# A change to a kernel

A Trainium2 kernel in raw Bass. Each change is traced through the code before it is run; then its result is given, and at the end why.

## The inputs

From the reference program:

~~~python
D_MODEL = 1024
BATCH = 1
SEQ = 512
DEPTH = 2
CHUNK = 64
N_META = 16
PAD_FRONT = 128 - N_META
Q_BLOCK = 128
NORM_EPS = 1e-6
NEG_INF = -1e30
A_HEADS = 8
A_DIM = 64
IDX_HEADS = 8
IDX_DIM = 64
IDX_SCALE = (IDX_DIM ** -0.5) * (IDX_HEADS ** -0.5)
TOPK_MAX = 256
B_HEADS = 4
B_DK = 64
B_DV = 128
GLA_GATE_RANK = 16
GLA_TAU = 16.0
C_HEADS = 4
C_DK = 64
C_DV = 128
ROPE_BASE = 10000.0
D_HEADS = 8
D_DIM = 64
REL_BUCKETS = 32
REL_MAX_DIST = 128
SPLIT_AB = (A_HEADS * A_DIM, A_HEADS * A_DIM, A_HEADS * A_DIM, A_HEADS * A_DIM,
            IDX_HEADS * IDX_DIM, IDX_DIM, IDX_HEADS,
            B_HEADS * B_DK, B_HEADS * B_DK, B_HEADS * B_DV, B_HEADS * B_DV, GLA_GATE_RANK)
SPLIT_CD = (C_HEADS * C_DK, C_HEADS * C_DK, C_HEADS * C_DV, C_HEADS * C_DV,
            D_HEADS * D_DIM, D_HEADS * D_DIM, D_HEADS * D_DIM, D_HEADS * D_DIM)
W_AB = sum(SPLIT_AB)
W_CD = sum(SPLIT_CD)
MIX_AB = A_HEADS * A_DIM + B_HEADS * B_DV
N_EVEN = (DEPTH + 1) // 2
def setup_inputs(seed=0):
    out = dict(first_inputs(seed))
    for name, value in second_inputs(seed + 1).items():
        if name != "x":
            out[name + "_2"] = value
    return out
def setup_inputs(seed=0):
    import zlib
    import numpy as np
    out = dict(_drawn_inputs(seed))
    spreads = {}
    factors = {'rel_bias': 6.849,
     'a_q_a_norm_2': 8.0,
     'a_kv_a_norm_2': 6.006,
     'a_q_head_norm_2': 8.0,
     'a_k_head_norm_2': 8.0,
     'ffn2_norm_2': 8.0,
     'a_pool_scale_2': 7.666}
    for name, (base, spread) in spreads.items():
        noise = np.random.default_rng([zlib.crc32(name.encode()), seed]).standard_normal(out[name].shape)
        drawn = base * np.exp(spread * noise) if base else spread * noise
        out[name] = __import__('jax').numpy.asarray(drawn.astype(out[name].dtype))
    for name, factor in factors.items():
        out[name] = (out[name] * factor).astype(out[name].dtype)
    return out
~~~

## The kernel

This version passes the check below. Parts that the changes do not touch are left out, as marked.

~~~python
import numpy as np
import concourse.bass as bass
from concourse import mybir
from contextlib import ExitStack
F32 = mybir.dt.float32
F32R = mybir.dt.float32r
ALU = mybir.AluOpType
ACT = mybir.ActivationFunctionType
AX = mybir.AxisListType
P = 128
D = 1024
KT = D // P
SEQ = 512
META = 16
T = SEQ + META
PAD = P - META
CH = 64
NT = SEQ // P
DFF = 2816
FT = DFF // P
BC = 256
EPS = 1e-6
NEG = -1e30
TAKEN = -3e38
TOPK = 128
HEADS = 8
HD = 64
LH = 4
LV = 128
IDX_SCALE = (64 ** -0.5) * (8 ** -0.5)
MQK = 96
ROPE = 32
NFFN = 4
GROUPS = ((0, 8), (8, 8), (16, 6))
def token_tile(t):
    return (0, META) if t == 0 else (META + P * (t - 1), P)
def shape_constants():
    out = {}
    p = np.arange(P)
    out["ident"] = np.eye(P)
    out["flip"] = np.eye(P)[::-1]
    rot = np.zeros((P, P))
    for m in range(P):
        if m % HD < HD // 2:
            rot[m + HD // 2, m] = -1.0
        else:
            rot[m - HD // 2, m] = 1.0
    out["rot"] = rot
    half = HD // 2
    inv = (np.float32(10000.0) ** (-np.arange(half, dtype=np.float32) / np.float32(half))).astype(np.float32)
    pos = (np.arange(T) + PAD).astype(np.float32)
    ang = (pos[None, :] * inv[p % half][:, None]).astype(np.float32)
    out["cos"], out["sin"] = np.cos(ang.astype(np.float64)), np.sin(ang.astype(np.float64))
    s, c = p[:, None], p[None, :]
    same = (s // CH == c // CH) & (c >= s)
    lg = np.log(1.0 - 2.0 ** (-5.0 - np.arange(LH)))
    out["decay"] = np.concatenate([np.where(same, np.exp(lg[h] * np.maximum(c - s, 0)), 0.0) for h in range(LH)], 1)
    out["chunk_tri"] = np.concatenate([same * 1.0] * 2, 1)
    i = np.arange(CH)
    out["xi"] = np.concatenate([np.exp(lg[2 * q + p // HD][:, None] * (i + 1)[None, :]) for q in range(2)], 1)
    out["zeta"] = np.stack([np.exp(lg[h] * (CH - 1 - p % CH)) for h in range(LH)], 1)
    out["zeta_meta"] = np.stack([np.exp(lg[h] * (META - 1 - np.minimum(p, META - 1))) for h in range(LH)], 1)
    out["chunk_decay"] = np.stack([np.exp(lg[2 * q + p // HD] * CH) for q in range(2)], 1)
    out["suffix"] = -1.0 * (s >= c)
    out["minus_one"] = -np.ones((P, P))
    out["before"] = 1.0 * (s < c)
    out["not_before"] = np.where(s < c, 0.0, NEG)
    out["causal"] = np.concatenate([np.zeros((P, SEQ - P)), np.where(c <= s, 0.0, NEG)], 1)
    reset = np.ones(T)
    reset[[0] + list(range(META, T, CH))] = 0.0
    out["reset"] = np.broadcast_to(reset, (P, T))
    mpos = np.arange(SEQ, dtype=np.float32).reshape(NT, P)
    minv = (np.float32(10000.0) ** (-np.arange(0, ROPE, 2, dtype=np.float32) / np.float32(ROPE))).astype(np.float32)
    mang = (mpos[:, :, None] * minv).astype(np.float32).astype(np.float64)
    out["mcos"] = np.cos(mang).transpose(1, 0, 2).reshape(P, -1)
    out["msin"] = np.sin(mang).transpose(1, 0, 2).reshape(P, -1)
    cnt = np.stack([np.concatenate([w / np.minimum(np.arange(1, 17), w)]) for w in (2, 4, 8, 16)])
    out["pool_head"] = np.broadcast_to(cnt.reshape(-1), (P, 64))
    cd = ("rot", "cos", "sin", "decay", "xi", "zeta", "zeta_meta", "chunk_decay", "suffix", "before", "not_before")
    mla = ("causal", "mcos", "msin", "pool_head")
    where, packs = {}, [[], [], []]
    for n, a in out.items():
        i = 1 if n in cd else 2 if n in mla else 0
        where[n] = (i, sum(x.shape[1] for x in packs[i]), a.shape[1])
        packs[i].append(a)
    return where, [np.ascontiguousarray(np.concatenate(x, 1).astype(np.float32)) for x in packs]
BIAS_SPAN = T + P - 1
def bucket_constants():
    rel = np.arange(BIAS_SPAN) - (T - 1)
    n = -rel
    ret = np.where(n < 0, 16, 0)
    n = np.abs(n)
    nf = np.maximum(n, 1).astype(np.float32)
    large = 8 + (np.log(nf / np.float32(8)) / np.float32(np.log(16.0)) * np.float32(8)).astype(np.int32)
    b = ret + np.where(n < 8, n, np.minimum(large, 15))
    return (np.arange(32)[:, None] == b[None, :]).astype(np.float32)
CONST, CONST_DATA = shape_constants()
BUCKETS = bucket_constants()
ROWS = (("norm_g", 16), ("final_g", 8), ("ffn1_norm_2", 16), ("mix_norm_2", 16), ("ffn2_norm_2", 16),
        ("a_q_a_norm_2", 3), ("a_kv_a_norm_2", 2), ("a_pool_scale_2", 4), ("gla_gate_b", 2), ("c_conv_w_2", 24))
ROW_AT = {}
_n = 0
for _name, _rows in ROWS:
    ROW_AT[_name] = _n
    _n += _rows
NROWS = _n
class Block:
    def __init__(self, weight, rows, cols, evac, form="F"):
        self.weight, self.rows, self.cols, self.evac, self.form = weight, rows, cols, evac, form
        self.kts = rows[1] // P
def weight_plan():
    blocks, first = [], {}
    def add(name, weight, layer, row0, nrows, col0, ncols, evac, form="F"):
        first[name] = len(blocks)
        for c in range(col0, col0 + ncols, BC):
            w = min(BC, col0 + ncols - c)
            n = (NT + (form == "T1")) if form[0] == "T" else -(-w // P)
            blocks.append(Block((weight, layer), (row0, nrows), [(c, w, 0)], evac * n, form))
    add("iq", "w_in_ab", 0, 0, D, 2048, 512, "A")
    first["narrow"] = len(blocks)
    blocks.append(Block(("w_in_ab", 0), (0, D), [(2560, 64, 0), (2560, 64, 64), (4168, 16, 128), (4168, 16, 144), (2624, 8, 160)], "AA"))
    add("aq", "w_in_ab", 0, 0, D, 0, 512, "A")
    add("ak", "w_in_ab", 0, 0, D, 512, 512, "A")
    add("bq", "w_in_ab", 0, 0, D, 2632, 256, "A")
    add("bk", "w_in_ab", 0, 0, D, 2888, 256, "A")
    add("ag", "w_in_ab", 0, 0, D, 1536, 512, "A")
    add("bg", "w_in_ab", 0, 0, D, 3656, 512, "A")
    add("av", "w_in_ab", 0, 0, D, 1024, 512, "A", "T1")
    add("bv", "w_in_ab", 0, 0, D, 3144, 512, "A", "T1")
    add("out_ab", "w_out_ab", 0, 0, D, 0, D, "D")
    add("cq", "w_in_cd", 0, 0, D, 0, 256, "A")
    add("ck", "w_in_cd", 0, 0, D, 256, 256, "A")
    add("dq", "w_in_cd", 0, 0, D, 1536, 512, "A")
    add("dk", "w_in_cd", 0, 0, D, 2048, 512, "A")
    add("cg", "w_in_cd", 0, 0, D, 1024, 512, "A")
    add("dg", "w_in_cd", 0, 0, D, 3072, 512, "A")
    add("cv", "w_in_cd", 0, 0, D, 512, 512, "A", "T1")
    add("dv", "w_in_cd", 0, 0, D, 2560, 512, "A", "T1")
    add("out_cd", "w_out_cd", 0, 0, D, 0, D, "D")
    first["second"] = len(blocks)
    def ffn(n, which, layer):
        first[f"ffn{n}"] = len(blocks)
        for t0, nt in GROUPS:
            for q in range(nt // 2):
                c = (t0 + 2 * q) * P
                blocks.append(Block((f"ffn{which}_w_gate_2", layer), (0, D), [(c, BC, 0)], "AA"))
                blocks.append(Block((f"ffn{which}_w_up_2", layer), (0, D), [(c, BC, 0)], "DD"))
            for q in range(D // BC):
                blocks.append(Block((f"ffn{which}_w_down_2", layer), (t0 * P, nt * P), [(q * BC, BC, 0)], "DD"))
# ... lines 150 to 175 left out
BLOCKS, FIRST, UNITS = weight_plan()
def units_before(b):
    return BLOCKS[b].unit0 if b < len(BLOCKS) else len(UNITS)
def evacs_before(b, engine):
    return sum(e == engine for e, _ in UNITS[:units_before(b)])
def program(nc, inp, const_in, buckets_in, out, bias_line):
    ctx = ExitStack()
    levels = []
    def push(name, shape, dtype=F32):
        guard = nc.sbuf_tensor(name, shape, dtype)
        levels.append(guard)
        return guard.__enter__()
    def pop_to(n):
        while len(levels) > n:
            levels.pop().__exit__(None, None, None)
    sems = {}
    def S(name):
        if name not in sems:
            sems[name] = ctx.enter_context(nc.semaphore(name))
        return sems[name]
    ps = ctx.enter_context(nc.psum_tensor("ps", [P, 8, 512], F32))
    H = push("H", [P, KT, T])
# ... lines 198 to 200 left out
    K = [push("K0", [P, CONST_DATA[0].shape[1]]), None, None]
# ... lines 202 to 205 left out
    def const(name, c0=0, n=None, rows=P):
        pack, at, width = CONST[name]
        return K[pack][0:rows, at + c0:at + (width if n is None else c0 + n)]
    ident = const("ident")
    xt = push("xt", [P, NT, D])
    xm = push("xm", [META, D])
# ... lines 212 to 220 left out
    SCW = [META + P * (j + 1) for j in range(NT)]
    SCO = [sum(SCW[:j]) for j in range(NT)]
# ... lines 223 to 233 left out
    NH = push("NH", [P, KT, T], F32R)
    NL = push("NL", [P, KT, T], F32R)
# ... lines 236 to 247 left out
    MH = push("MH", [P, KT, T], F32R)
    ML = push("ML", [P, KT, T], F32R)
# ... lines 250 to 265 left out
    K[1] = push("K1", [P, CONST_DATA[1].shape[1]])
# ... lines 267 to 297 left out
    GH = push("GH", [P, KT, SEQ], F32R)
    GL = push("GL", [P, KT, SEQ], F32R)
    K[2] = push("K2", [P, CONST_DATA[2].shape[1]])
# ... lines 301 to 337 left out
        def __init__(self, src, n, gain_at, width, hi=None, lo=None, plain=None):
            self.src, self.n, self.gain_at, self.w, self.hi, self.lo, self.plain = src, n, gain_at, width, hi, lo, plain
# ... lines 340 to 365 left out
    def banks(b0, width, rows=P):
        return ps[0:rows, b0:b0 + 2, 0:width // 2]
    def halves(ap, width):
        return ap.rearrange("p (a b) -> p a b", a=2) if len(ap.shape) == 2 else ap
    RAWC = []
# ... lines 371 to 375 left out
    def load_block(sp, b):
        blk = BLOCKS[b]
        if b >= 2:
            sp.wait_ge(S("weights_low"), b - 1)
        w = inp[blk.weight[0]][blk.weight[1]]
        r0, nr = blk.rows
        for c0, n, to in blk.cols:
            src = w[r0:r0 + nr, c0:c0 + n].rearrange("(k p) c -> p k c", p=P)
            sp.dma_start(raw[:, b % 2, 0:blk.kts, to:to + n], src).then_inc(S(f"raw_ready_{b % 2}"), 16)
    def blk_cols(b):
        blk = BLOCKS[b]
        c0, n, to = blk.cols[-1]
        return to + n
    def split_high(act, b):
        if b >= len(BLOCKS):
            return
        act.wait_ge(S(f"raw_ready_{b % 2}"), RAWC[b])
        if b >= 2:
            act.wait_ge(S("unit_done"), units_before(b - 1))
        k, w = BLOCKS[b].kts, blk_cols(b)
        nc.scalar.activation(wh[:, b % 2, 0:k, 0:w], raw[:, b % 2, 0:k, 0:w], ACT.Copy).then_inc(S("weights_high"), 1)
    def split_low(pool, b):
        pool.wait_ge(S("weights_high"), b + 1)
        k, w = BLOCKS[b].kts, blk_cols(b)
        nc.gpsimd.tensor_tensor(wl[:, b % 2, 0:k, 0:w], raw[:, b % 2, 0:k, 0:w],
                                wh[:, b % 2, 0:k, 0:w].bitcast(F32), ALU.subtract).then_inc(S("weights_low"), 1)
    def wait_slot(pe, u, ring, fresh):
        if u - ring >= fresh:
            e, n = UNITS[u - ring]
            pe.wait_ge(S("evac_act" if e == "A" else "evac_dve"), n)
# ... lines 406 to 437 left out
    H_READY = {"cd": evacs_before(FIRST["out_ab"], "D"), "first": evacs_before(FIRST["out_cd"], "D"),
# ... lines 439 to 465 left out
    def norm_pe(pe, name):
        n = norms[name]
        i, m0 = tiles_before[name]
        pe.wait_ge(S("square_added"), m0 + n.n)
        w = n.w // 2
        for h in range(2):
            last = nc.tensor.matmul(ps[:, 4 + h, 0:w], const('minus_one'), rstd[:, h * w:(h + 1) * w], start=True, stop=True)
        last.then_inc(S("norm_summed"), 1)
    def norm_dve(dve, name):
# ... lines 475 to 485 left out
        def low(m):
            dve.wait_ge(S("norm_high"), n.low0 + m + 1)
            nc.vector.tensor_tensor(n.lo(m), tmp[:, m % 2, 0:n.w], n.hi(m).bitcast(F32), ALU.subtract).then_inc(S("norm_low"), 1)
# ... lines 489 to 499 left out
    def norm_ready(pe, name):
        m0 = norms[name].low0
        return lambda k: pe.wait_ge(S("norm_low"), m0 + k + 1)
    chain = {}
    def step(eng, ins):
        key = "dve_step" if eng is dve_e[0] else "act_step" if eng is act_e[0] else "pool_step"
        chain[key] = chain.get(key, 0) + 1
        ins.then_inc(S(key), 1)
        eng.wait_ge(S(key), chain[key])
    dve_e, act_e = [None], [None]
    def tri_const(kind):
        return (lambda p_: const("chunk_tri")) if kind == "gla" else (lambda p_: const("decay", 256 * p_, 256))
    class Lin:
        def __init__(self, tag, q_state, q_in, k_in, khf, kh, v, mask, decay, state, att, ob, stat, gate, tile0, center):
            self.tag, self.q_state, self.q_in, self.k_in, self.khf, self.kh = tag, q_state, q_in, k_in, khf, kh
            self.v, self.mask, self.decay, self.state, self.att, self.ob = v, mask, decay, state, att, ob
            self.stat, self.gate, self.tile0, self.center = stat, gate, tile0, center
    LSTEPS = [(t, p_) for t in range(NT + 1) for p_ in range(2)]
    def lin_pe(pe, L, ready):
        tg = L.tag
        ready(pe)
        for t in range(NT + 1):
# ... lines 522 to 524 left out
            for p_ in range(2):
                last = nc.tensor.transpose(ps[0:n, t % 2, p_ * P:(p_ + 1) * P], L.khf[:, p_, c0:c0 + n], ident)
            last.then_inc(S(tg + "_keys_turned"), 1)
        def mixed(t):
            c0, n = token_tile(t)
            pe.wait_ge(S(tg + "_normed"), t + 1)
            if t < 2:
                pe.wait_ge(S(tg + "_keys_out"), NT + 1)
            if t >= 2:
                pe.wait_ge(S(tg + "_gated"), t - 1)
            for q in range(4):
                last = nc.tensor.transpose(ps[:, t % 2, q * P:q * P + n], L.ob[0:n, t % 2, q * P:(q + 1) * P], ident[0:n, 0:n])
            last.then_inc(S(tg + "_turned"), 1)
        for i, (t, p_) in enumerate(LSTEPS):
# ... lines 539 to 542 left out
            for h in range(2):
                r = slice(h * HD, h * HD + HD)
                last = nc.tensor.matmul(ps[0:n, 2 + h, 0:n], L.k_in[r, p_, c0:c0 + n], L.q_in[r, p_, c0:c0 + n],
                                        start=True, stop=True)
            last.then_inc(S(tg + "_att"), 1)
            pe.wait_ge(S(tg + "_keys_out"), t + 1)
# ... lines 549 to 551 left out
            for ci, (r0, rn) in enumerate(chunks):
                last = nc.tensor.matmul(ps[:, 4 + ci, 0:256], L.kh[r0:r0 + rn, t, p_ * P:(p_ + 1) * P],
                                        L.v[r0:r0 + rn, t, p_ * 256:(p_ + 1) * 256], start=True, stop=True)
            last.then_inc(S(tg + "_contrib"), 1)
            pe.wait_ge(S(tg + "_att_out"), i + 1)
# ... lines 557 to 560 left out
            for h in range(2):
                o = ps[0:n, 6 + h, 0:P]
                last = nc.tensor.matmul(o, L.att[0:n, s, h, 0:n], L.v[0:n, t, (2 * p_ + h) * P:(2 * p_ + h + 1) * P],
                                        start=True, stop=True)
                if t:
                    r = slice(h * HD, h * HD + HD)
                    for ci in range(2):
                        if ci and h == 0:
                            pe.wait_ge(S(tg + "_state"), state_count(i, 1))
                        last = nc.tensor.matmul(ps[ci * CH:(ci + 1) * CH, 6 + h, 0:P],
                                                L.q_state[r, p_, c0 + ci * CH:c0 + (ci + 1) * CH],
                                                L.state[r, (2 * t - 2 + ci) % 3, p_, h * P:(h + 1) * P],
                                                start=False, stop=True, skip_group_check=True)
            last.then_inc(S(tg + "_out"), 1)
            if p_ == 0 and t >= 1:
                mixed(t - 1)
        mixed(NT)
    def updates_after(i):
        return i + 1 if i < 2 else 2 * i
    def state_count(i, ci):
        t, p_ = LSTEPS[i]
        if ci:
            return 2 * i - 1
        return p_ + 1 if t == 1 else 2 * i - 4
# ... lines 585 to 587 left out
        def normalise(t):
            c0, n = token_tile(t)
            st = L.stat
            dve.wait_ge(S(tg + "_spread"), t + 1)
            step(dve, nc.vector.reciprocal(st[0:n, 3, :], st[0:n, 2, :]))
            for h in range(LH):
                o = L.ob[0:n, t % 2, h * P:(h + 1) * P]
                if L.center:
                    ins = nc.vector.tensor_scalar(o, o, st[0:n, 1, h:h + 1], st[0:n, 3, h:h + 1], ALU.add, ALU.mult)
                else:
                    ins = nc.vector.tensor_scalar(o, o, st[0:n, 3, h:h + 1], None, ALU.mult)
            ins.then_inc(S(tg + "_normed"), 1)
        def gate(t):
            c0, n = token_tile(t)
            gate_dve(dve, tg, t, ps[:, t % 2, :], L.gate, L.tile0, t)
# ... lines 603 to 630 left out
    def stats_dve(dve, L, t):
        if not L.center:
            return
        c0, n = token_tile(t)
        dve.wait_ge(S(L.tag + "_out_read"), 2 * t + 2)
        nc.vector.tensor_scalar(L.stat[0:n, 1, :], L.stat[0:n, 0, :], -1.0 / LV, None, ALU.mult).then_inc(S(L.tag + "_mean"), 1)
# ... lines 637 to 656 left out
            for h in range(2):
                hh = 2 * p_ + h
                ins = nc.scalar.activation(L.ob[0:n, t % 2, hh * P:(hh + 1) * P], ps[0:n, 6 + h, 0:P], ACT.Copy,
                                           accum_out=L.stat[0:n, 0, hh:hh + 1])
            ins.then_inc(S(tg + "_out_read"), 1)
            if p_ == 1:
                act.wait_ge(S(tg + "_out_read"), 2 * t + 2)
                if L.center:
                    act.wait_ge(S(tg + "_mean"), t + 1)
                for h in range(LH):
                    kw = dict(bias=L.stat[0:n, 1, h:h + 1]) if L.center else {}
                    ins = nc.scalar.activation(rstd[0:n, h * P:(h + 1) * P], L.ob[0:n, t % 2, h * P:(h + 1) * P], ACT.Square,
                                               accum_out=L.stat[0:n, 4, h:h + 1], **kw)
                step(act, ins)
                nc.scalar.activation(L.stat[0:n, 2, :], L.stat[0:n, 4, :], ACT.Sqrt, scale=1.0 / LV, bias=EPS).then_inc(S(tg + "_spread"), 1)
                if t >= 1:
                    gate_act(act, tg, t - 1, L.tile0, t - 1)
        gate_act(act, tg, NT, L.tile0, NT)
    def gate_dve(dve, tag, i, src, gate, tile0, tile, off=0):
        c0, n = token_tile(tile)
        c0 -= off
        dve.wait_ge(S(tag + "_turned"), i + 1)
        if i >= 2:
            dve.wait_ge(S(tag + "_mix_low"), i - 1)
        t4 = tmp[:, i % 2, 0:4 * n].rearrange("p (q c) -> p q c", q=4)
        s4 = src.rearrange("p (q c) -> p q c", q=4)[:, :, 0:n]
        if gate is None:
            ins = nc.vector.tensor_copy(t4, s4)
        else:
            ins = nc.vector.tensor_tensor(t4, s4, gate[:, :, c0:c0 + n], ALU.mult)
        ins.then_inc(S(tag + "_gated"), 1)
        hi, lo = mixparts[tag](tile0)
        dve.wait_ge(S(tag + "_mix_high"), i + 1)
        nc.vector.tensor_tensor(lo[:, :, c0:c0 + n], t4, hi[:, :, c0:c0 + n].bitcast(F32), ALU.subtract).then_inc(S(tag + "_mix_low"), 1)
    def gate_act(act, tag, i, tile0, tile, off=0):
        c0, n = token_tile(tile)
        c0 -= off
        act.wait_ge(S(tag + "_gated"), i + 1)
        t4 = tmp[:, i % 2, 0:4 * n].rearrange("p (q c) -> p q c", q=4)
        nc.scalar.activation(mixparts[tag](tile0)[0][:, :, c0:c0 + n], t4, ACT.Copy).then_inc(S(tag + "_mix_high"), 1)
    class Soft:
        def __init__(self, tag, tiles, q, k, v, key_tiles, width, scale, bias, off, lg, pt, oa, mx, gate, tile0, meta):
            self.tag, self.tiles, self.q, self.k, self.v, self.key_tiles = tag, tiles, q, k, v, key_tiles
            self.width, self.scale, self.bias, self.off, self.lg, self.pt = width, scale, bias, off, lg, pt
            self.oa, self.mx, self.gate, self.tile0, self.meta = oa, mx, gate, tile0, meta
            self.skip = HEADS * meta
            self.steps = [(t, h) for t in tiles for h in range(HEADS)]
    def soft_pe(pe, A, ready):
        tg = A.tag
        ready(pe)
        N = len(A.steps)
        def scores(i):
            t, h = A.steps[i]
            c0, n = token_tile(t)
            c0 -= A.off
            w = A.width(t) // 2
            if i >= 2:
                pe.wait_ge(S(tg + "_logits"), i - 1)
            if i % HEADS == 2 and i > HEADS:
                pe.wait_ge(S(tg + "_gated"), i // HEADS)
            for x in range(2):
                last = nc.tensor.matmul(ps[0:n, 2 * (i % 2) + x, 0:w], A.q(h, c0, n), A.k(h, x * w, w), start=True, stop=True)
            last.then_inc(S(tg + "_scores"), 1)
        def turn(i):
            t, h = A.steps[i]
            c0, n = token_tile(t)
            pe.wait_ge(S(tg + "_exp"), i + 1)
            if i >= 2 + A.skip:
                pe.wait_ge(S(tg + "_turned_out"), i - 1 - A.skip)
            if i >= 2:
                if A.meta:
                    pe.wait_ge(S(tg + "_meta_out"), i - 1)
            if A.meta and i >= 2:
                pe.wait_ge(S(tg + "_values_out"), i - 1)
            if A.meta:
                last = nc.tensor.transpose(ps[0:META, 5 + 2 * (i % 2), 0:n], A.lg[0:n, i % 2, 0:META], ident[0:n, 0:n])
            k0 = META if A.meta else 0
            for j in range(t):
                last = nc.tensor.transpose(ps[:, 4 + 2 * (i % 2), j * P:j * P + n], A.lg[0:n, i % 2, k0 + j * P:k0 + (j + 1) * P], ident[0:n, 0:n])
            last.then_inc(S(tg + "_probs_turned"), 1)
        def values(i):
            t, h = A.steps[i]
            c0, n = token_tile(t)
            if i >= A.skip:
                pe.wait_ge(S(tg + "_turned_out"), i + 1 - A.skip)
            if A.meta:
                pe.wait_ge(S(tg + "_meta_out"), i + 1)
            if i >= 2:
                pe.wait_ge(S(tg + "_values_out"), i - 1)
            kts = ([0] if A.meta else []) + list(range(1, t + 1))
            for x, kt in enumerate(kts):
                kn = META if kt == 0 else P
                a0 = 4 * P if kt == 0 else (kt - 1) * P
                last = nc.tensor.matmul(ps[0:n, 5 + 2 * (i % 2), 256:256 + HD], A.pt[0:kn, i % 2, a0:a0 + n], A.v(kt, h),
                                        start=(x == 0), stop=(x == len(kts) - 1))
            last.then_inc(S(tg + "_values"), 1)
        def mixed(ti):
            t = A.tiles[ti]
            c0, n = token_tile(t)
            i = HEADS * ti + HEADS - 1
            pe.wait_ge(S(tg + "_values_out"), i + 1)
            pe.wait_ge(S(tg + "_logits"), min(i + 2, N))
            for q in range(4):
                last = nc.tensor.transpose(ps[:, 0, q * P:q * P + n], A.oa[0:n, ti % 2, q * P:(q + 1) * P], ident[0:n, 0:n])
            last.then_inc(S(tg + "_turned"), 1)
        scores(0)
        for i in range(N):
            if i + 1 < N:
                scores(i + 1)
            turn(i)
            if i >= 1:
                values(i - 1)
                if i % HEADS == 0:
                    mixed(i // HEADS - 1)
        values(N - 1)
        mixed(len(A.tiles) - 1)
    def soft_dve(dve, A, ready):
        tg = A.tag
        ready(dve)
        N = len(A.steps)
        def logits(i):
            t, h = A.steps[i]
            c0, n = token_tile(t)
            w = A.width(t)
            dve.wait_ge(S(tg + "_scores"), i + 1)
            if i >= 2:
                dve.wait_ge(S(tg + "_probs_turned"), i - 1)
            b = A.bias(dve, i, t, h, n, w)
            nc.vector.scalar_tensor_tensor(out=halves(A.lg[0:n, i % 2, 0:w], w), in0=ps[0:n, 2 * (i % 2):2 * (i % 2) + 2, 0:w // 2],
                                           scalar=A.scale, in1=halves(b, w), op0=ALU.mult, op1=ALU.add).then_inc(S(tg + "_logits"), 1)
            dve.wait_ge(S(tg + "_logits"), i + 1)
            nc.vector.tensor_reduce(A.mx[0:n, i % 2, :], A.lg[0:n, i % 2, 0:w], AX.X, ALU.max, negate=True).then_inc(S(tg + "_max"), 1)
        def spread(i):
            t, h = A.steps[i]
            c0, n = token_tile(t)
            if A.meta:
                dve.wait_ge(S(tg + "_probs_turned"), i + 1)
                if i >= 2:
                    dve.wait_ge(S(tg + "_values"), i - 1)
                nc.vector.tensor_copy(A.pt[0:META, i % 2, 4 * P:4 * P + n], ps[0:META, 5 + 2 * (i % 2), 0:n]).then_inc(S(tg + "_meta_out"), 1)
            dve.wait_ge(S(tg + "_exp"), i + 1)
            step(dve, nc.vector.reciprocal(A.mx[0:n, 2 + i % 2, :], A.mx[0:n, 2 + i % 2, :]))
        def out(i):
            t, h = A.steps[i]
            c0, n = token_tile(t)
            ti = i // HEADS
            dve.wait_ge(S(tg + "_values"), i + 1)
            if ti >= 2 and h == 0:
                dve.wait_ge(S(tg + "_turned"), ti - 1)
            nc.vector.tensor_scalar(A.oa[0:n, ti % 2, h * HD:(h + 1) * HD], ps[0:n, 5 + 2 * (i % 2), 256:256 + HD],
                                    A.mx[0:n, 2 + i % 2, :], None, ALU.mult).then_inc(S(tg + "_values_out"), 1)
        logits(0)
        for i in range(N):
            if i + 1 < N:
                logits(i + 1)
            spread(i)
            if i >= 1:
                out(i - 1)
                if i % HEADS == 0:
                    ti = i // HEADS - 1
                    gate_dve(dve, tg, ti, ps[:, 0, :], A.gate, A.tile0, A.tiles[ti], A.off)
        out(N - 1)
        ti = len(A.tiles) - 1
        gate_dve(dve, tg, ti, ps[:, 0, :], A.gate, A.tile0, A.tiles[ti], A.off)
    def soft_act(act, A, ready):
        tg = A.tag
        ready(act)
        N = len(A.steps)
        def exps(i):
            t, h = A.steps[i]
            c0, n = token_tile(t)
            act.wait_ge(S(tg + "_max"), i + 1)
            if i >= 2:
                act.wait_ge(S(tg + "_values_out"), i - 1)
            w = A.width(t)
            nc.scalar.activation(A.lg[0:n, i % 2, 0:w], A.lg[0:n, i % 2, 0:w], ACT.Exp, bias=A.mx[0:n, i % 2, :],
                                 accum_out=A.mx[0:n, 2 + i % 2, :]).then_inc(S(tg + "_exp"), 1)
        def turned(i):
            t, h = A.steps[i]
            c0, n = token_tile(t)
            act.wait_ge(S(tg + "_probs_turned"), i + 1)
            if i >= 2:
                act.wait_ge(S(tg + "_values"), i - 1)
            nc.scalar.activation(A.pt[:, i % 2, 0:t * P], ps[:, 4 + 2 * (i % 2), 0:t * P], ACT.Copy).then_inc(S(tg + "_turned_out"), 1)
# ... lines 841 to 848 left out
    SB_TILES = [4, 3, 2, 1, 0]
    SB_STEPS = [(h, i) for h in range(HEADS) for i in SB_TILES]
    SB_AT = {4: 0, 3: 128, 2: 384, 1: 768, 0: 1280}
    def sb_width(i):
        return SEQ if i == 0 else SEQ - P * (i - 1)
    def sb_q0(i):
        return META if i == 0 else META + P * (i - 1)
    def sb_head(h):
        return slice((h % 2) * HD, (h % 2) * HD + HD), h // 2
    def sb_z(pe, h, i, bank, stop):
        r, p_ = sb_head(h)
        k0, kn = token_tile(i)
        w = sb_width(i)
        return nc.tensor.matmul(ps[0:kn, bank, 0:w], dkT[r, p_, k0:k0 + kn], dqT[r, p_, sb_q0(i):sb_q0(i) + w], start=True, stop=stop)
    def sb_pe(pe):
        def mm_z(h, stop):
            r, p_ = sb_head(h)
            return nc.tensor.matmul(ps[0:META, 6 + h % 2, (h // 2) * META:(h // 2 + 1) * META], dkT[r, p_, 0:META], dqT[r, p_, 0:META],
                                    start=True, stop=stop)
        for h in range(HEADS):
            last = mm_z(h, True)
        last.then_inc(S("mm_z"), 1)
        pe.wait_ge(S("mm_soft"), 1)
        for h in range(HEADS):
            mm_z(h, False)
            o = ps[0:META, 6 + h % 2, (h // 2) * META:(h // 2 + 1) * META]
            nc.tensor.matmul(o, const("suffix", 0, META, META), mm[0:META, (h % 2) * 64 + (h // 2) * META:(h % 2) * 64 + (h // 2 + 1) * META], start=False, stop=False)
            last = nc.tensor.matmul(o, ident[0:META, 0:META], const("not_before", 0, META, META), start=False, stop=True)
        last.then_inc(S("mm_sum"), 1)
        pe.wait_ge(S("mm_weight"), 1)
        for h in range(HEADS):
            last = nc.tensor.matmul(ps[0:META, 6, h * HD:(h + 1) * HD], mmw[0:META, (h % 2) * 64 + (h // 2) * META:(h % 2) * 64 + (h // 2 + 1) * META],
                                    dv[0:META, 0, h * HD:(h + 1) * HD], start=True, stop=True)
        last.then_inc(S("mm_out"), 1)
        def z(n):
            h, i = SB_STEPS[n]
            if n >= 3:
                pe.wait_ge(S("sb_abs"), n - 2)
            sb_z(pe, h, i, n % 3, True).then_inc(S("sb_z"), 1)
        def sums(n):
            h, i = SB_STEPS[n]
# ... lines 890 to 901 left out
            if i:
                last = nc.tensor.matmul(ps[:, bank, 0:P], ident, const("not_before"), start=False, stop=True)
            last.then_inc(S("sb_sum"), 1)
        def values(h):
            pe.wait_ge(S("sb_weight"), 5 * h + 5)
            if h >= 2:
                pe.wait_ge(S("sb_out"), h - 1)
            if h < 2:
                pe.wait_ge(S("mm_done"), 1)
            for t in range(1, NT + 1):
                for x, i in enumerate(range(0, t + 1)):
                    k0, kn = token_tile(i)
                    q = P * (t - 1) + META - sb_q0(i)
                    last = nc.tensor.matmul(ps[:, 6 + h % 2, (t - 1) * HD:t * HD], weight[0:kn, h % 2, SB_AT[i] + q:SB_AT[i] + q + P],
                                            dv[0:kn, i, h * HD:(h + 1) * HD], start=(x == 0), stop=(x == t))
            last.then_inc(S("sb_values"), 1)
# ... lines 918 to 926 left out
        for t in range(NT + 1):
# ... lines 928 to 931 left out
            for q in range(4):
                last = nc.tensor.transpose(ps[:, t % 2, q * P:q * P + n], od[0:n, t, q * P:(q + 1) * P], ident[0:n, 0:n])
            last.then_inc(S("sb_turned"), 1)
    def sb_dve(dve):
# ... lines 936 to 945 left out
        nc.vector.tensor_tensor(m3, m3, const("before", 0, META, META).rearrange("p (a b) -> p a b", a=1).broadcast_to([META, 8, META]), ALU.mult).then_inc(S("mm_soft"), 1)
# ... lines 947 to 961 left out
        def softplus(n):
            h, i = SB_STEPS[n]
            kn, w = token_tile(i)[1], sb_width(i)
            dve.wait_ge(S("sb_ln"), 2 * n + 2)
            dst = soft[0:kn, h % 2, SB_AT[i]:SB_AT[i] + w]
            ins = nc.vector.tensor_tensor(dst, dst, tmp[0:kn, n % 2, 0:w], ALU.add)
            if i:
                step(dve, ins)
                d = soft[:, h % 2, SB_AT[i]:SB_AT[i] + P]
                ins = nc.vector.tensor_tensor(d, d, const("before"), ALU.mult)
            ins.then_inc(S("sb_soft"), 1)
        def out(h):
            dve.wait_ge(S("sb_values"), h + 1)
            nc.vector.tensor_copy(od[:, 1:5, h * HD:(h + 1) * HD], ps[:, 6 + h % 2, 0:4 * HD].rearrange("p (t e) -> p t e", t=4)).then_inc(S("sb_out"), 1)
# ... lines 976 to 994 left out
        def ln(n):
            h, i = SB_STEPS[n]
            kn, w = token_tile(i)[1], sb_width(i)
            act.wait_ge(S("sb_abs"), n + 1)
            a = tmp[0:kn, n % 2, 0:w]
            nc.scalar.activation(a, a, ACT.Exp).then_inc(S("sb_ln"), 1)
            act.wait_ge(S("sb_ln"), 2 * n + 1)
            nc.scalar.activation(a, a, ACT.Ln, bias=1.0).then_inc(S("sb_ln"), 1)
        def weights(n):
            h, i = SB_STEPS[n]
            kn, w = token_tile(i)[1], sb_width(i)
            act.wait_ge(S("sb_sum"), n + 1)
            if n >= 10:
                act.wait_ge(S("sb_values"), h - 1)
            nc.scalar.activation(weight[0:kn, h % 2, SB_AT[i]:SB_AT[i] + w], ps[0:kn, 3 + n % 3, 0:w], ACT.Exp).then_inc(S("sb_weight"), 1)
# ... lines 1010 to 1017 left out
    PAIRS = 4
    GROUP_BLOCKS = 2 * PAIRS + D // BC
    GROUP_UNITS = 2 * GROUP_BLOCKS
    GROUP_ACT, GROUP_DVE, GROUP_HIDDEN = 2 * PAIRS, 2 * PAIRS + KT, 2 * PAIRS
    def ffn_groups(eng, f, body):
        with eng.Fori(0, 2) as g:
            body(f, FIRST[f"ffn{f}"], PAIRS, g, 0)
        body(f, FIRST[f"ffn{f}"] + 2 * GROUP_BLOCKS, GROUPS[2][1] // 2, 0, FT * f + 2 * GROUP_HIDDEN)
    def hidden_before(f, g0):
        return FT * f if g0 == 0 else g0
# ... lines 1028 to 1045 left out
    def ffn_pool(pool, f):
        def body(f, b0, pairs, g, h0):
            for j in range(2 * pairs + 4):
                b = b0 + j
                k = KT if j < 2 * pairs else 2 * pairs
                pool.wait_ge(S("weights_high"), g * GROUP_BLOCKS + (b + 1))
                nc.gpsimd.tensor_tensor(wl[:, b % 2, 0:k, :], raw[:, b % 2, 0:k, :], wh[:, b % 2, 0:k, :].bitcast(F32),
                                        ALU.subtract).then_inc(S("weights_low"), 1)
        ffn_groups(pool, f, body)
# ... lines 1055 to 1059 left out
            def high(b):
                if b + 2 >= len(BLOCKS):
                    return
                act.wait_ge(S(f"raw_ready_{b % 2}"), g * (8 * GROUP_BLOCKS) + RAWC[b + 2])
                act.wait_ge(S("unit_done"), g * GROUP_UNITS + units_before(b + 1))
                k = BLOCKS[b + 2].kts if pairs != PAIRS else KT
                nc.scalar.activation(wh[:, b % 2, 0:k, :], raw[:, b % 2, 0:k, :], ACT.Copy).then_inc(S("weights_high"), 1)
# ... lines 1067 to 1134 left out
    C_IN, CV_OUT = FIRST["conv_in"], FIRST["conv_out"]
    def heads96(ap):
        return ap.rearrange("p (h e) -> p h e", h=HEADS)
# ... lines 1138 to 1158 left out
    def second_pool(pool):
        ffn_pool(pool, 0)
        for b in range(M_IN, F1):
            split_low(pool, b)
        ffn_pool(pool, 1)
        ffn_pool(pool, 2)
        for b in range(C_IN, FIRST["ffn3"]):
            split_low(pool, b)
        ffn_pool(pool, 3)
# ... lines 1168 to 1269 left out
    def pool_out_dve(dve):
        for g in range(4):
            dve.wait_ge(S("pool_mixed"), g + 1)
            if g >= 2:
                dve.wait_ge(S("pool_low"), g - 1)
            sc = gain[:, ROW_AT["a_pool_scale_2"] + g:ROW_AT["a_pool_scale_2"] + g + 1]
            nc.vector.tensor_scalar(tmp[:, g % 2, 0:SEQ], ps[:, 4 + g, :], sc, None, ALU.mult).then_inc(S("pool_scaled"), 1)
            dve.wait_ge(S("pool_high"), g + 1)
            nc.vector.tensor_tensor(GL[:, g, :], tmp[:, g % 2, 0:SEQ], GH[:, g, :].bitcast(F32), ALU.subtract).then_inc(S("pool_low"), 1)
# ... lines 1279 to 1348 left out
    def second_pe(pe):
# ... lines 1350 to 1356 left out
        for b in range(Q_UP, KV_UP):
            gemm(pe, b, lambda m: lath[:, m, :], lambda m: latl[:, m, :], BLOCKS[M_IN].unit0, False, norm_ready(pe, "qlat") if b == Q_UP else None)
            if b == Q_UP:
                norm_pe(pe, "kvlat")
                pe.wait_ge(S("norm_root"), tiles_before["kvlat"][0] + 1)
                for t in range(NT):
                    last = nc.tensor.transpose(ps[:, 4, t * ROPE:(t + 1) * ROPE], kr[:, t * P:(t + 1) * P], ident[0:ROPE, 0:ROPE])
                last.then_inc(S("kr_turned"), 1)
                pe.wait_ge(S("second_in"), 64)
                pe.wait_ge(S("pooled"), 4)
                pe.wait_ge(S("kr_out"), 1)
                for g in range(4):
                    nc.tensor.matmul(ps[:, 4 + g, :], wpool[:, g, :], ut[:, g, :], start=True, stop=True).then_inc(S("pool_mixed"), 1)
        for b in range(KV_UP, M_OUT):
            gemm(pe, b, lambda m: lath[:, 3 + m, :], lambda m: latl[:, 3 + m, :], BLOCKS[M_IN].unit0, False, norm_ready(pe, "kvlat") if b == KV_UP else None)
        pe.wait_ge(S("pool_scaled"), 4)
        n = 0
        for j in range(NT):
            for which in range(2):
                pe.wait_ge(S("head_normed"), n + 1)
                x = heads96(qtok[:, j, :] if which == 0 else ktok[:, :])
                for g in range(2):
                    if n >= 2:
                        pe.wait_ge(S("head_out"), 2 * (n - 2) + g + 1)
                    for h in range(4):
                        last = nc.tensor.transpose(ps[0:MQK, 4 + 2 * which + g, h * P:(h + 1) * P], x[:, 4 * g + h, :], ident)
                    last.then_inc(S("head_turned"), 1)
                n += 1
        soft_pe(pe, mla, lambda e: e.wait_ge(S("head_out"), 4 * NT))
        def mixed_ready(k):
            if k == 0:
                pe.wait_ge(S("mla_mix_low"), NT)
                pe.wait_ge(S("pool_low"), 4)
# ... lines 1390 to 1402 left out
        for g in range(2 * NT):
# ... lines 1404 to 1406 left out
            for k in range(4):
                if g < 2:
                    pe.wait_ge(S("evac_dve"), UNITS[len(UNITS) - KT + k0 + k][1])
                last = nc.tensor.transpose(ps[:, 4 + g % 4, k * P:(k + 1) * P], H[:, k0 + k, META + t * P:META + (t + 1) * P], ident)
            last.then_inc(S("out_turned"), 1)
    gla = Lin("gla", bqT, bqT, bkT, e3, kh, bv, tri_const("gla"), lambda p_, c: dec[:, p_, c:c + 1], state, att, ob, stat, bgT, 4, False)
    dsa = Soft("dsa", [0, 1, 2, 3, 4],
               lambda h, c0, n: aqT[(h % 2) * HD:(h % 2) * HD + HD, h // 2, c0:c0 + n],
               lambda h, c0, n: akT[(h % 2) * HD:(h % 2) * HD + HD, h // 2, c0:c0 + n],
               lambda kt, h: av[0:token_tile(kt)[1], kt, h * HD:(h + 1) * HD],
               None, lambda t: META + P * t, HD ** -0.5, None, 0, lg, pt, oa, mx, agT, 0, True)
    def strip_at(t):
        return T - P if t == 0 else SEQ - P * t
    def dsa_bias(dve, i, t, h, n, w):
        if t == 0:
            return strip[0:n, h, 400:400 + w]
        dve.wait_ge(S("bias_masked"), i - HEADS + 1)
        return bm[0:n, i % 2, 0:w]
    dsa.bias = dsa_bias
    B_AB = FIRST["out_ab"]
    halfT = T // 2
    def index_pe(pe):
        pe.wait_ge(S("evac_act"), evacs_before(FIRST["aq"], "A"))
        for j in range(NT):
            last = nc.tensor.matmul(ps[:, 4, j * 8:(j + 1) * 8], baw[32:40, META + j * P:META + (j + 1) * P], ident[32:40, 32:40],
                                    start=True, stop=True)
        last.then_inc(S("head_weights"), 1)
        i = 0
        for j in range(NT):
            for h in range(HEADS):
# ... lines 1437 to 1443 left out
                for x in range(2):
                    last = nc.tensor.matmul(ps[:, 4 + 2 * s + x, 0:w], iqT[r, h // 2, META + j * P:META + (j + 1) * P],
                                            ikT[r, x * w:(x + 1) * w], start=True, stop=True)
                last.then_inc(S("index_scores"), 1)
                i += 1
        pe.wait_ge(S("index_relu"), 4 * 8)
        for p_ in range(2):
            for x in range(2):
                last = nc.tensor.matmul(ps[:, 4 + 2 * p_ + x, 0:halfT], gate_w2[:, p_ * P:(p_ + 1) * P],
                                        baw[0:16, x * halfT:(x + 1) * halfT], start=True, stop=True)
        last.then_inc(S("gate_logits"), 1)
    def index_act(act):
# ... lines 1456 to 1517 left out
    def topk_dve(dve):
        for j in range(NT):
            sc = score[:, SCO[j]:SCO[j] + SCW[j]]
            last64 = score[0:CH, SCO[j] + SCW[j] - CH:SCO[j] + SCW[j]]
            step(dve, nc.vector.memset(last64, NEG))
            for _ in range(TOPK // 8):
                step(dve, nc.vector.max(top8[:, :], sc))
                step(dve, nc.vector.match_replace(sc, top8[:, :], sc, TAKEN))
            step(dve, nc.vector.tensor_scalar(sc, sc, TAKEN / 2, NEG, ALU.is_gt, ALU.mult))
            nc.vector.memset(last64, NEG).then_inc(S("selected"), 1)
    def gla_prep_dve(dve):
        dve.wait_ge(S("evac_act"), evacs_before(FIRST["ag"], "A"))
        dve.wait_ge(S("decays"), 3)
        nc.vector.tensor_tensor(bqT[:, :, :], bqT[:, :, :], e1[:, :, :], ALU.mult).then_inc(S("gla_scaled"), 1)
        nc.vector.tensor_tensor(e3[:, :, :], bkT[:, :, :], e3[:, :, :], ALU.mult).then_inc(S("gla_scaled"), 1)
        dve.wait_ge(S("gla_scaled"), 2)
        nc.vector.tensor_tensor(bkT[:, :, :], bkT[:, :, :], e2[:, :, :], ALU.mult).then_inc(S("gla_scaled"), 1)
    def ab_evac(act, b):
# ... lines 1536 to 1538 left out
        for i in range(len(blk.evac)):
# ... lines 1540 to 1554 left out
            ins.then_inc(S("evac_act"), 1)
    ret = Lin("ret", cqx, cqT, ckT, ckT, kh1, cv, tri_const("ret"), lambda p_, c: const("chunk_decay", p_, 1), state1, att1, ob1, stat1, cgT, 0, True)
    C0 = FIRST["cq"]
    C_OUT = FIRST["out_cd"]
    READY_CD = evacs_before(FIRST["dq"], "A")
    def rotate_pe(pe):
        pe.wait_ge(S("evac_act"), READY_CD)
        for n, x in enumerate((cqT, ckT)):
            for p_ in range(2):
                i = 2 * n + p_
                if i >= 2:
                    pe.wait_ge(S("rotated_read"), i - 1)
                for h in range(2):
                    last = nc.tensor.matmul(ps[:, 4 + 2 * (i % 2) + h, 0:halfT], const("rot"), x[:, p_, h * halfT:(h + 1) * halfT], start=True, stop=True)
                last.then_inc(S("rotated"), 1)
    def rotate_dve(dve):
# ... lines 1571 to 1587 left out
    def add_out_dve(dve, b, wide, scale=1.0):
        for i in range(2):
            u = BLOCKS[b].unit0 + i
            m = 2 * ((b - out_base(b)) % 4) + i
            dve.wait_ge(S("unit_done"), u + 1)
            if wide:
                nc.vector.scalar_tensor_tensor(out=halves(H[:, m, :], T), in0=banks(2 * (u % 2), T), scalar=scale,
                                               in1=halves(H[:, m, :], T), op0=ALU.mult, op1=ALU.add).then_inc(S("evac_dve"), 1)
            else:
                nc.vector.scalar_tensor_tensor(out=H[:, m, META:T], in0=ps[:, u % 4, :], scalar=scale,
                                               in1=H[:, m, META:T], op0=ALU.mult, op1=ALU.add).then_inc(S("evac_dve"), 1)
    def out_base(b):
        return max(FIRST[n] for n in ("out_ab", "out_cd", "mla_out", "conv_out") if FIRST[n] <= b)
    def nk(m):
        return NH[:, m, :]
    def nlk(m):
        return NL[:, m, :]
# ... lines 1605 to 1691 left out
    def _(dve):
# ... lines 1693 to 1708 left out
        for b in range(B_AB, B_AB + 4):
            add_out_dve(dve, b, True)
        norm_dve(dve, "cd")
        dve.wait_ge(S("const_cd_in"), 16)
# ... lines 1713 to 1716 left out
        for b in range(C_OUT, C_OUT + 4):
            add_out_dve(dve, b, True)
        norm_dve(dve, "first")
        second_dve(dve)
    @block.tensor
    def _(pe):
        pe.wait_ge(S("const_in"), 16)
        pe.wait_ge(S("meta_in"), 16)
        for k in range(KT):
            last = nc.tensor.transpose(ps[:, 4, k * META:(k + 1) * META], xm[:, k * P:(k + 1) * P], ident[0:META, 0:META])
        last.then_inc(S("turned_in"), 1)
        for g in range(2 * NT):
# ... lines 1729 to 1733 left out
            for k in range(4):
                last = nc.tensor.transpose(ps[:, 4 + (g + 1) % 4, k * P:(k + 1) * P], xt[:, t, (k0 + k) * P:(k0 + k + 1) * P], ident)
            last.then_inc(S("turned_in"), 1)
        pe.wait_ge(S("rows_in"), 16 * len(ROWS))
        pe.wait_ge(S("h_done"), 2 * NT - 2)
        nc.tensor.transpose(ps[:, 5, 0:NROWS], rows[:, :], ident[0:NROWS, 0:NROWS]).then_inc(S("turned_in"), 1)
        pe.wait_ge(S("bias_in"), 32)
        for x, (c0, n) in enumerate(((0, 328), (328, BIAS_SPAN - 328))):
            last = nc.tensor.matmul(ps[0:HEADS, x, 0:n], rb[:, :], onehot[:, c0:c0 + n], start=True, stop=True)
        last.then_inc(S("bias_line_ps"), 1)
        pe.wait_ge(S("h_done"), 2 * NT + 2)
        norm_pe(pe, "ab")
        pe.wait_ge(S("bias_rows"), 2)
        for b in range(B_AB):
            if b == FIRST["aq"]:
                pe.wait_ge(S("gate_w_in"), 16)
                index_pe(pe)
            gemm(pe, b, nk, nlk, 0, True, norm_ready(pe, "ab") if b == 0 else None)
        def gla_ready(pe):
            pe.wait_ge(S("evac_act"), evacs_before(B_AB, "A"))
            pe.wait_ge(S("gla_scaled"), 3)
# ... lines 1755 to 1757 left out
        for h in range(HEADS):
            if h >= 2:
                pe.wait_ge(S("strip_out"), h - 1)
            for x in range(2):
                last = nc.tensor.matmul(ps[:, 2 * (h % 2) + x, 0:halfT], const("flip"), strip[:, h, x * halfT:(x + 1) * halfT], start=True, stop=True)
            last.then_inc(S("strip_turned"), 1)
        soft_pe(pe, dsa, lambda e: e.wait_ge(S("strip_out"), HEADS))
        def out_ready(k):
            if k == 0:
                pe.wait_ge(S("dsa_mix_low"), NT + 1)
                pe.wait_ge(S("gla_mix_low"), NT + 1)
        for b in range(B_AB, B_AB + 4):
            gemm(pe, b, mixh, mixl, BLOCKS[B_AB].unit0, True, out_ready if b == B_AB else None)
        norm_pe(pe, "cd")
        pe.wait_ge(S("const_cd_in"), 16)
        n1, l1, m1, ml1 = (lambda m: NH1[:, m, :]), (lambda m: NL1[:, m, :]), (lambda m: MH1[:, m, :]), (lambda m: ML1[:, m, :])
        for b in range(C0, C_OUT):
            if b == FIRST["dk"]:
                rotate_pe(pe)
            gemm(pe, b, n1, l1, BLOCKS[C0].unit0, True, norm_ready(pe, "cd") if b == C0 else None)
        def ret_ready(pe):
            pe.wait_ge(S("evac_act"), evacs_before(C_OUT, "A"))
            pe.wait_ge(S("rotary_done"), 5)
# ... lines 1781 to 1783 left out
        def out_ready1(k):
            if k == 0:
                pe.wait_ge(S("ret_mix_low"), NT + 1)
                pe.wait_ge(S("sb_mix_low"), NT + 1)
        for b in range(C_OUT, C_OUT + 4):
            gemm(pe, b, m1, ml1, BLOCKS[C_OUT].unit0, True, out_ready1 if b == C_OUT else None)
        norm_pe(pe, "first")
        second_pe(pe)
    return ctx
def kernel(**inputs):
# ... lines 1794 to 1797 left out
    for name in inputs:
        a = np.ascontiguousarray(inputs[name])
        arrays["in_" + name] = a
        inp[name] = nc.dram_tensor("in_" + name, a.shape, F32, kind="ExternalInput").ap()
    for name, a in (("const0", CONST_DATA[0]), ("const1", CONST_DATA[1]), ("const2", CONST_DATA[2]), ("buckets", BUCKETS)):
        arrays["in_" + name] = a
        inp[name] = nc.dram_tensor("in_" + name, a.shape, F32, kind="ExternalInput").ap()
    out = nc.dram_tensor("out_0", (1, SEQ, D), F32, kind="ExternalOutput").ap()
    bias_line = nc.dram_tensor("bias_line", (HEADS, BIAS_SPAN), F32, kind="Internal").ap()
# ... lines 1807 to 1811 left out
~~~

## The check

Each version is built for the chip and then run in the instruction-level simulator with its race detector on. The run must end, and the outputs must be finite and agree with the reference within bounds. A version can fail by a data race, a semaphore race, a deadlock, NaN or inf, wrong values, a read of memory that it has not written, or a refusal by the build. The simulator fills memory that was never written with NaN and refuses most reads of bytes that still belong to an earlier tile. The race detector takes semaphore waits and drains, with what follows from them, as order. Queue order serves between TensorE's matmuls and transposes, except in the row-tile case below; on another engine it does not order a compute instruction's write after an earlier compute instruction's read, whatever the distance. It also counts as data races, when nothing orders them, two engines on one PSUM bank and 32-partition quadrant, reads included; two matmuls from different row tiles of one tiling mode into one bank and quadrant; and two Pool instructions in which different Q7 cores both read or both write the same 16 partitions, the cores being counted from each operand's start partition. A wait on an engine's compute instruction covers its earlier compute instructions. Most reads of SBUF or PSUM bytes last written under another tensor's name are refused, padding included.

## Change 1, to the kernel above

~~~diff
--- before.py
+++ after.py
@@ -734,6 +734,9 @@
             for j in range(t):
                 last = nc.tensor.transpose(ps[:, 4 + 2 * (i % 2), j * P:j * P + n], A.lg[0:n, i % 2, k0 + j * P:k0 + (j + 1) * P], ident[0:n, 0:n])
             last.then_inc(S(tg + "_probs_turned"), 1)
+        def fill(i):
+            for _ in range(3):
+                nc.tensor.matmul(ps[:, 5 + 2 * (i % 2), 320:512], ident, K[0][:, 0:192], start=True, stop=True)
         def values(i):
             t, h = A.steps[i]
             c0, n = token_tile(t)
@@ -763,6 +766,7 @@
         for i in range(N):
             if i + 1 < N:
                 scores(i + 1)
+            fill(i)
             turn(i)
             if i >= 1:
                 values(i - 1)
~~~

### Trace

1. The diff, in order.
   - Hunk 1 adds `fill(i)` in `soft_pe`: three fp32 matmuls into `ps[:, 5 + 2 * (i % 2), 320:512]`. That is bank 5 or 7, all 128 partitions, 192 columns, with stationary `ident`, moving `K[0][:, 0:192]` and `start=True`. It has no wait and no increment.
   - Hunk 2 calls `fill(i)` between `scores(i + 1)` and `turn(i)`. Both `dsa` and `mla` go through `soft_pe`.

2. Are the operands legal? `ident` is a [128,128] fp32 slice of K0. Pack 0 begins with ident (128 columns) and flip (128 columns), so columns 0:192 exist and were loaded under K0; `ident` itself is used for transposes throughout. Contraction over 128 partitions, 192 output columns and one 2 KiB bank (columns 320 to 511) are all in bounds. Both inputs are fp32 in SBUF and the output is fp32 in PSUM, so no operand problem shows.

3. Do the extra writes damage data? `values` uses columns 256:320, the meta transpose uses 0:n with n at most 128, and the filler starts at 320, so bytes are disjoint. `start=True` clears the written bits of the whole bank. Could that break an accumulation? The matmuls of `values(i-1)` are issued consecutively into bank `5 + 2*((i-1)%2)`, and `fill(i)` is issued before or after that loop, never inside it. Each group's `start=(x == 0)` also begins afresh. The numbers are unharmed.

4. Who else touches banks 5 and 7? On DVE, `spread(i)` reads `ps[0:META, 5 + 2 * (i % 2), 0:n]` and increments `_meta_out`. `out(i)` reads `ps[0:n, 5 + 2 * (i % 2), 256:256 + HD]` and increments `_values_out`. ACT's `turned` reads bank 4 or 6 only. So the filler for step i shares its bank with both DVE reads of step i-2. The Trainium skill's PSUM page says that two engines on one bank and quadrant collide even at disjoint columns; disjoint bytes do not excuse it.

5. First trips on PE, in `dsa` (meta true, skip 8). Before the loop: scores(0). At i=0: scores(1), fill(0) on bank 5, turn(0). At i=1: scores(2) waits `_logits` >= 1, fill(1) on bank 7, turn(1), values(0) into bank 5 incrementing `_values` to 1. At i=2: scores(3) waits `_logits` >= 2, then fill(2) writes bank 5, and only then does turn(2) reach `pe.wait_ge(S(tg + "_values_out"), i - 1)`, value 1.

6. DVE over the same span: logits(0), logits(1), spread(0), logits(2), spread(1), out(0). The `out(0)` call waits `_values` >= 1 and reads bank 5, partitions 0:16, columns 256:320. Does any wait on PE before fill(2) cover it?
   - `_logits` >= 2 is met by logits(1), which precedes out(0) on DVE.
   - turn(1) waits `_exp` >= 2. That follows `_max` 2, again logits(1); `exps(1)` has no `_values_out` wait because i < 2.
   - values(0) waits `_meta_out` >= 1, which is spread(0), also before out(0).
   - `_gated` is waited in `scores` only for `i % HEADS == 2 and i > HEADS`, so not for scores(3).

   None covers out(0). In fact out(0) becomes ready exactly when values(0) finishes, which is when fill(2) becomes free to run.

7. Could DVE hold out(0) until after fill(2)? Nothing on DVE up to out(0) waits for fill(2): it increments nothing itself, and out(0) precedes any wait that reaches turn(2)'s `_probs_turned` (spread(2) comes after it). The pair is unordered both ways.

8. A middle trip, i=12: fill(12) on bank 5 follows scores(13) with `_logits` >= 12, so logits(11) is done; out(10) comes later on DVE, after logits(12) and spread(11). The strongest `_values_out` knowledge is through exps(11), which waited for 10, meaning out(9). Still open. At i=9, `mixed(0)` in trip 8 waited `_values_out` >= 8, covering out(7), so that trip alone closes for bank 7.

9. The last trip of `dsa`, i=39: fill(39) on bank 7 against out(37), with `_logits` >= 38 from scores(40) absent because i + 1 = 40 is not below N. It is open too. `mla` has the same order for banks 5 and 7, without meta.

10. What about fill(0) against users of bank 5 before `soft_pe`? `ready` waits `strip_out` >= HEADS for `dsa` and `head_out` >= 4*NT for `mla`. Some earlier readers sit in partly left-out `lin_dve`, so nothing is concluded there, and the finding does not depend on it.

11. Deadlock is not introduced, since the filler neither waits nor increments. Values stay right. The remaining fault is the bank conflict first met at fill(2) against out(0) in `dsa`, unordered on every schedule. The forecast is a data race on PSUM bank 5, quadrant 0.

Verdict before the run: it fails with a data race (chance of passing: 3 in 100).

### Result

The version failed with a data race.

~~~text
PsumBankConflict: PSUM bank conflict (core 0): DVE READ(ps) and the earlier PE WRITE(ps) both use PSUM bank 5, partitions 0-31, and nothing orders them: the earlier instruction is PE instruction #2001 and engine DVE is only synchronized with PE instructions through #1996.
Prior Instruction I-10028 :  PE Matmult out=[dt.float32@ps_set+2880:[[4096, 128], [1, 192]]] in=[dt.float32@K0_set:[[1168, 128], [1, 192]], dt.float32@K0_set:[[1168, 128], [1, 128]]] start_tensor_calc=True stop_tensor_calc=True tile_size=(128, 128) tile_position=(0, 0) 
Current Instruction I-4692 : DVE TensorScalarPtr wait:S[dsa_values]>=1 out=[dt.float32@oa_set:[[1024, 16], [1, 64]]] in=[dt.float32@ps_set+2816:[[4096, 16], [1, 64]], dt.float32@mx_set+2:[[4, 16], [1, 1]]] op0=AluOpType.mult reverse0=False op1=AluOpType.bypass reverse1=False apply_transpose=False is_tensor_scalar_addr=False is_scalar_tensor_tensor=False is_tensor_tensor_scan=False negate_second_output=False  update:S[dsa_values_out]++1
~~~

## Trying a fix

Steps 5 to 7 found this fault. `I-10028`, PE #2001, is the third matmul of `fill(2)`; `I-4692` is `out(0)` on DVE. DVE's `dsa_values` knowledge stops at #1996. Before writing, `fill(i)` needs `_values_out` >= i - 1, in `mla` too.

~~~diff
--- before.py
+++ after.py
@@ -736,4 +736,6 @@
             last.then_inc(S(tg + "_probs_turned"), 1)
         def fill(i):
+            if i >= 2:
+                pe.wait_ge(S(tg + "_values_out"), i - 1)
             for _ in range(3):
                 nc.tensor.matmul(ps[:, 5 + 2 * (i % 2), 320:512], ident, K[0][:, 0:192], start=True, stop=True)
~~~

The wait puts `out(i - 2)`, and `spread(i - 2)` before it on DVE, ahead of `fill(i)`. Later reads of that bank follow `_probs_turned` or `_values`, both incremented by PE after the filler. `exps(i)` already needs the same count before `turn(i)`, so no new cycle arises. `values(i - 2)` was issued a trip earlier. The remaining risk is entry: `fill(0)` and `fill(1)` run unguarded; the `dsa` pair was already passed, and for `mla` `head_out` covers the transposes' readers. Chance of passing: 93 in 100.

The patched version passed the check.

The run confirms that `_values_out` >= i - 1 ahead of the filler suffices in `dsa` and `mla`; the patched version was not run on a chip. The patch cures the fault and keeps all three matmuls. It gives up the overlap of `fill(i)` with a pending `out(i - 2)`. Placing the filler inside `turn`, directly after its `_exp` wait and before its transposes, should serve too; that was not run. After the whole of `turn` it would not serve in `dsa`, since `spread(i)` reads the bank once `_probs_turned` is raised. That `head_out` covers the transposes' readers rests on left-out lines.

## Why change 1 failed

The rule that decides is bank and quadrant, not bytes, as the Trainium skill's PSUM page states. Before the change, from step 2 on, PE wrote banks 5 and 7 in `dsa` only after the `_values_out` wait of `turn`, and in `mla` after the one in `values`. A chip would be harmed when the two accesses overlap: the same page reports `PSUM_COLLISION` and wrong data for colliding reads.

The trace in hindsight. The forecast was right. Steps 4 to 6 decided it: the shared bank, and no PE wait that reaches `out(0)` before `fill(2)`.

Two slips leave the finding intact. Step 9: "`_logits` >= 38 from scores(40)"; the code's `i - 1` gives 39. Step 8: "so that trip alone closes for bank 7"; trips 17, 25 and 33 close too, for example `mixed(1)` in trip 16 waits `_values_out` >= 16, covering `out(15)`.

The failing run stopped in `dsa`, so it did not show the `mla` occurrence. The patched version ran both with the wait in place. Step 10 rightly left the partly unseen `lin_dve` open.

To carry over. When a matmul is added to a PSUM bank that another engine reads or writes in the same quadrants, check that semaphore waits and drains, with what follows from them, put that engine's earlier accesses before the new matmul and its later accesses after it, for example by a wait before the new matmul in PE order, and by a wait of that engine on an increment attached to the new matmul or to a later PE matmul or transpose. Disjoint columns in one bank and quadrant do not help.
